# A change to a kernel

A Trainium2 kernel in raw Bass. Each change is traced through the code before it is run; then its result is given, and at the end why.

## The inputs

From the reference program:

~~~python
D_MODEL = 1024
BATCH = 1
SEQ = 128
DEPTH = 2
DEC_BATCH = 1
DEC_SEQ = 256
PAST_LEN = 128
GRID_W = 64
HEAD_DIM = 64
A_HEADS = 4
A_KV = 2
WINDOW = 128
B_HEADS = 4
B_KV = 2
Q_BLOCK = 128
ROPE_THETA = 10000.0
ROPE_QUARTER = HEAD_DIM // 4
SSM_HEADS = 8
SSM_HEAD_DIM = 64
D_SSM = SSM_HEADS * SSM_HEAD_DIM
SSM_GROUPS = 2
SSM_STATE = 64
CONV_W = 3
CHUNK = 128
XBC_DIM = D_SSM + 2 * SSM_GROUPS * SSM_STATE
D_MIX = A_HEADS * HEAD_DIM + B_HEADS * HEAD_DIM + D_SSM
IN_SIZES = (A_HEADS * HEAD_DIM, A_KV * HEAD_DIM, A_KV * HEAD_DIM,
            B_HEADS * HEAD_DIM, B_KV * HEAD_DIM, B_KV * HEAD_DIM,
            D_SSM, XBC_DIM, 2 * SSM_HEADS)
D_IN = (A_HEADS + 2 * A_KV + B_HEADS + 2 * B_KV) * HEAD_DIM + D_SSM + XBC_DIM + 2 * SSM_HEADS
N_EGROUPS = 4
EXPERTS_PER_GROUP = 4
N_EXPERTS = N_EGROUPS * EXPERTS_PER_GROUP
TOP_K_IN_GROUP = 2
D_EXPERT = 256
EPS = 1e-6
kernel_name = 'hymba_prefix_diffusion_step'
f32 = jnp.float32
~~~

The reference program's inputs, by name, type and shape:

~~~text
x_prompt: float32 [1, 128, 1024]
x_sample: float32 [1, 256, 1024]
cache_a_k: float32 [1, 2, 128, 2, 64]
cache_a_v: float32 [1, 2, 128, 2, 64]
cache_b_k: float32 [1, 2, 128, 2, 64]
cache_b_v: float32 [1, 2, 128, 2, 64]
state_ssm_fwd: float32 [1, 2, 8, 64, 64]
state_ssm_bwd: float32 [1, 2, 8, 64, 64]
c: float32 [1, 1024]
c_ctx: float32 [1024]
norm1_g: float32 [2, 1024]
norm2_g: float32 [2, 1024]
final_norm_g: float32 [1024]
w_ada: float32 [2, 1024, 6144]
b_ada: float32 [2, 6144]
w_in: float32 [2, 1024, 2320]
a_sink: float32 [2, 4]
q_norm_g: float32 [2, 64]
k_norm_g: float32 [2, 64]
conv_w: float32 [2, 3, 768]
conv_b: float32 [2, 768]
dt_bias: float32 [2, 2, 8]
a_log: float32 [2, 2, 8]
d_skip: float32 [2, 8]
ssm_norm_g: float32 [2, 512]
w_out: float32 [2, 1024, 1024]
w_router_group: float32 [2, 1024, 4]
b_router_group: float32 [2, 4]
w_router_expert: float32 [2, 1024, 16]
b_router_expert: float32 [2, 16]
w_gate: float32 [2, 16, 1024, 256]
w_up: float32 [2, 16, 1024, 256]
w_down: float32 [2, 16, 256, 1024]
~~~

## The kernel

This version passes the check below. Parts that the changes do not touch are left out, as marked.

~~~python
from contextlib import ExitStack
import numpy as np
import concourse.bass as bass
from concourse import mybir
from concourse.alu_op_type import AluOpType as ALU
ACT = mybir.ActivationFunctionType
F32 = mybir.dt.float32
F32R = mybir.dt.float32r
BF16 = mybir.dt.bfloat16
I32 = mybir.dt.int32
AX = mybir.AxisListType
P = 128
DEPTH, D, SEQ, DEC = 2, 1024, 128, 256
KD = D // P
TILES = (SEQ + DEC) // P
TOK = TILES * P
HD = 64
NH, NKV = 4, 2
SH, SG, DS = 8, 2, 512
XBC, DT = 768, 16
DT_PAD = 32
D_IN = 2320
OFF_B, OFF_Z, OFF_XBC, OFF_DT = 512, 1024, 1536, 2304
NG, EPG, FE = 4, 4, 256
NE = NG * EPG
EPS = 1e-6
SCALE = HD ** -0.5
# ... lines 28 to 33 left out
PARTS = 6
# ... lines 35 to 39 left out
N_PROW = 92
T_DTB, T_AL, T_DSK, T_SINK, T_BG, T_BE, T_GQK = 0, 16, 32, 40, 44, 48, 64
N_TAB = T_GQK + 6 * HD
# ... lines 43 to 45 left out
R_PICK = R_EIGHT + DT
N_PCOL = R_PICK + 2 * (NG + NE)
AT_TAB = 0
AT_WR = AT_TAB + DEPTH * N_TAB
# ... lines 50 to 65 left out
    key = np.arange(DEC)[None, :]
# ... lines 67 to 90 left out
def parameters(i):
    t = np.zeros((P, N_PARAMS), np.float32)
    tab = t[:, AT_TAB:AT_WR].reshape(P, DEPTH, N_TAB)
# ... lines 94 to 98 left out
        for name, at in (("dt_bias", T_DTB), ("a_log", T_AL), ("d_skip", T_DSK), ("a_sink", T_SINK),
                         ("b_router_group", T_BG), ("b_router_expert", T_BE)):
# ... lines 101 to 114 left out
BLOCKS = [(m, t) for m in range(TILES) for t in range(2)]
HEADS = [(m, t, kv, i) for m, t in BLOCKS for i in range(2) for kv in range(NKV)]
PAIRS = len(HEADS) // 2
# ... lines 118 to 167 left out
def layer_steps(l):
# ... lines 169 to 182 left out
    at = heads.index(("scores", 2))
    heads[at:at] = [("ssm_off", 1)]
    at = heads.index(("scores", 3))
    heads[at:at] = [("ssm_off", 2)]
    at = heads.index(("scale", PAIRS - 1)) + 1
    heads[at:at] = [("wsplit", 0)]
    at = heads.index(("scores", 2))
# ... lines 190 to 209 left out
    at = experts.index(("combine",))
    experts[at:at] = ahead[4:]
    if ahead:
        at = experts.index(("weights", 0))
        experts[at:at] = [("ada_turn", l + 1, 0)]
    if l + 1 in ROUNDED:
        at = experts.index(("turn_hid", 0, NE - 1))
# ... lines 217 to 219 left out
def build(nc, a, a_out):
# ... lines 221 to 263 left out
        return key[0] in ("w_hi", "h_hi")
# ... lines 265 to 269 left out
    for n, key in enumerate(pieces):
        if key in late:
# ... lines 272 to 279 left out
        if key in held_by:
# ... lines 281 to 283 left out
        elif key in [("ada", x, 1, k) for x in ROUNDED for k in (2, 3)]:
# ... lines 285 to 294 left out
        for n, key in enumerate(more_pieces):
            key = (key[0], l, *key[1:])
            place[key], in_slot[key] = more_slots[n % len(more_slots)], n // len(more_slots) + 1
    with ExitStack() as ctx:
        def sb(name, shape, dt=F32, c=ctx):
            return c.enter_context(nc.sbuf_tensor(name, shape, dt))[:]
# ... lines 301 to 307 left out
                n[0] += 1
                return n[0]
            return more
        xT = sb("xT", [P, KD, TOK])
# ... lines 312 to 318 stand in the diff
            ring_r = sb("ring_r", [P, RING, PIECE], F32R, c=shared)
        with ExitStack() as shared:
            sb("ring_front", [P, KD * TOK + H_AT * PIECE], c=shared)
            hT_hi = sb("hT_hi", [P, KD, TOK], F32R, c=shared)
# ... lines 323 to 328 left out
        tab = par[:, AT_TAB:AT_WR].rearrange("p (l n) -> p l n", l=DEPTH)
# ... lines 330 to 337 left out
        amul = sb("amul", [P, DEPTH, 2, KD, 2])
        eps_col = sb("eps_col", [P, 1])
        sides = sb("sides", [P, 2, P], F32R)
        ones = sb("ones", [P, P])
# ... lines 342 to 348 stand in the diff
        def c_(name, n=P):
            return const[:, C_AT[name]:C_AT[name] + n]
        mix = ExitStack()
        with mix:
            row = sb("row", [P, TILES, 1024], c=mix)
            with ExitStack() as after_gate:
                m_hi = sb("m_hi", [P, 4, TOK], F32R, c=after_gate)
            z = sb("z", [P, TILES, DS], c=mix)
            with ExitStack() as after_scan:
                o_lo = sb("o_lo", [P, 4, TOK], F32R, c=after_scan)
            xbc = sb("xbc", [P, 6, TOK], c=mix)
            with ExitStack() as after_scores:
                o_hi = sb("o_hi", [P, 4, TOK], F32R, c=after_scores)
            with ExitStack() as ahead_of_qk:
                w_hi0 = sb("w_hi0", [P, PIECE], F32R, c=ahead_of_qk)
            qkT = sb("qkT", [P, 6, TOK], c=mix)
            with ExitStack() as ahead_of_state:
# ... lines 366 to 373 left out
            dtd = sb("dtd", [P, TILES, SH], c=mix)
            skip = sb("skip", [P, TILES, SH], c=mix)
            cbd = sb("cbd", [P, 32], c=mix)[:, 0:2]
            with ExitStack() as shared_late:
                pT = sb("pT", [P, 2, NKV, 3, 2, P], c=shared_late)
                oT = sb("oT", [P, 4, TOK], c=shared_late)
            with ExitStack() as ahead_of_masks:
                h_f = sb("h_f", [P, KD, TOK], c=ahead_of_masks)
            ud = sb("ud", [P, 2, 2, SH, P], F32R, c=mix)
            da_hi = sb("da_hi", [P, TILES, DT], F32R, c=mix)
            da_lo = sb("da_lo", [P, TILES, DT], c=mix)
            mm = sb("mm", [P, SH, P], c=mix)
            cbw = sb("cbw", [P, SH, P], c=mix)
            hin = sb("hin", [P, 2, 2 * P], c=mix)
            tmp = sb("tmp", [P, 3, DS], c=mix)
            stout = sb("stout", [P, 2, 4, HD], c=mix)
            dts = sb("dts", [P, TILES, DT], c=mix)
# ... lines 391 to 399 stand in the diff
        with moe:
            splits.append(sb("split2", [P, 2, PIECE], F32R, c=moe))
            h_hi = sb("h_hi", [P, TILES, KD, P], F32R, c=moe)
            h_lo = sb("h_lo", [P, TILES, KD, P], F32R, c=moe)
            sel = sb("sel", [P, TILES, NG, P], F32R, c=moe)
            with ExitStack() as ahead_of_gather:
# ... lines 406 to 408 left out
            with ExitStack() as ahead_of_gather:
# ... lines 410 to 444 left out
        const_in, pcol_in, par_in = (sem(n) for n in ("const_in", "pcol_in", "par_in"))
        x_in = [sem(f"x_in{half}") for half in range(2)]
        dve_step, act_step, pool_step = (sem(n) for n in ("dve_step", "act_step", "pool_step"))
# ... lines 448 to 450 left out
        setup_act, setup_dve = sem("setup_act"), sem("setup_dve")
        sig, per = {}, {}
        dve_steps, act_steps, pool_steps = counter(), counter(), counter()
# ... lines 454 to 460 stand in the diff
        more_full = [[sem(f"more{l}_bank{b}_full") for b in range(7)] for l in range(DEPTH)]
        more_read = [[sem(f"more{l}_bank{b}_read") for b in range(8)] for l in range(DEPTH)]
        more_ring = [{b: sem(f"more{l}_ring{b}_full") for b in more_slots} for l in range(DEPTH)]
        more_units = [sem(f"more{l}_units_spent") for l in range(DEPTH)]
        more_sig = [{n: sem(f"more{l}_{n}") for n in ("sel", "sgl", "yhi", "whi", "wlo", "hthi", "sq", "fold")} for l in range(DEPTH)]
# ... lines 466 to 470 left out
        more_fills, more_reads = [[0] * 8 for _ in range(DEPTH)], [[0] * 8 for _ in range(DEPTH)]
        more_units_count = [counter() for _ in range(DEPTH)]
# ... lines 473 to 478 left out
        def fill(key, b=None):
# ... lines 480 to 492 left out
        def bank(key):
            return psum[:, uses[key][0], :]
        def filled(key):
            return full_sem(key), 1
        def full(key):
            return full_sem(key), uses[key][1]
        def was_read(key):
            return read_sem(key), 1
# ... lines 501 to 523 left out
        def in_hi(l, name):
            return sig["in_hi"], per["in_hi"] * l + IN_HI[l][name]
        def in_lo(l, name):
# ... lines 527 to 556 left out
        def _(pe):
            ident = c_("ident")
            def ada(l, t, k):
# ... lines 560 to 568 left out
                if k == KD - 1:
                    last.then_inc(*filled(key))
# ... lines 571 to 573 left out
            def ada_turn(l, t):
# ... lines 575 to 578 left out
                last.then_inc(*filled(("adaT", l, t)))
            def keep(key, n, b):
                pe.wait_ge(*fill(key, b))
                for i in range(n):
                    last = pe.matmul(bank(key), ident_b, mask_b.rearrange("p b k -> p (b k)"), start=True, stop=True,
                                     skip_group_check=True)
                    if i == n - 2:
                        last.then_inc(*filled(key))
                last.then_inc(*was_read(key))
            def sums(l, n):
# ... lines 589 to 596 left out
                last.then_inc(*filled(key))
# ... lines 598 to 600 left out
            def first(j):
# ... lines 602 to 609 left out
                last.then_inc(*filled(key))
                used_with(key, key)
            def first_turn(j):
# ... lines 613 to 615 left out
                for i in range(2):
                    last = pe.matmul(psum[:, 7, 2 * i:2 * i + 2], ada_rows[:, i * P:(i + 1) * P], pcol[:, R_QUADS:R_QUADS + 2],
                                     start=True, stop=True, skip_group_check=True)
                last.then_inc(*filled(key))
# ... lines 620 to 622 left out
            def dt_rows(l):
                pe.wait_ge(*taken(("dtT", l)))
                pe.wait_ge(*fill(("dt", l), uses["dtT", l][0]))
                dst = bank(("dt", l))[:, TOK:TOK + TILES * DT]
                for m in range(TILES):
# ... lines 628 to 633 stand in the diff
                pe.wait_ge(sig["shift_wr"], per["shift_wr"] * l + 1)
                pe.wait_ge(*fill(key, 5))
                dst = bank(key)
                pe.matmul(dst[:, 0:n], ones, shift_sum.rearrange("p j n -> p (j n)"), start=True, stop=True, skip_group_check=True)
                for j in range(2):
                    last = pe.transpose(dst[0:96, (1 + j) * P:(2 + j) * P], shift_in[:, j, :].bitcast(F32), ident)
                last.then_inc(*filled(key))
            def router(l, c):
# ... lines 642 to 646 left out
                pe.matmul(dst[:, 0:TOK], wr_x[:, c, :, :].rearrange("p b n -> p (b n)"), x_hi[:, c % 2, :], start=(c == 0),
                          stop=(c == KD - 1), skip_group_check=True)
                last = pe.matmul(dst[0:64, 0:TOK], wr_x[:, c, 0:2, :].rearrange("p b n -> p (b n)"), x_lo[:, c % 2, :], start=False,
                                 stop=(c == KD - 1), skip_group_check=True)
                last.then_inc(*(filled(key) if c == KD - 1 else (sig["routed"], 1)))
            def moe(l, kind, arg):
                if kind == "weights":
# ... lines 654 to 663 left out
                    last.then_inc(*filled(("cwT", l, p)))
                    for g in range(NG):
# ... lines 666 to 669 left out
                        last.then_inc(*filled(("selT", l, p, g)))
# ... lines 671 to 676 left out
                    last.then_inc(*filled(("cwg", l, p)))
                elif kind == "gather":
# ... lines 679 to 681 left out
                    for n in range(KD * arg[1], KD * (arg[1] + 1)):
# ... lines 683 to 697 left out
                        last.then_inc(*filled(("xg", l, p, t, i)))
# ... lines 699 to 771 left out
            for l in range(DEPTH):
                for step in STEPS[l]:
# ... lines 774 to 782 left out
                    elif kind == "xbc":
# ... lines 784 to 786 left out
                        for i in range(KD // 2):
# ... lines 788 to 792 left out
                            for kk in range(2):
# ... lines 794 to 807 left out
                                if k % 4 == 3:
                                    for q in range(4):
                                        at = k - 3 + q
# ... lines 811 to 879 left out
                    elif kind == "turn_qk":
# ... lines 881 to 884 left out
                        for t in range(2):
                            pe.wait_ge(*fill(("qkT", l, m, t)))
                            dst = bank(("qkT", l, m, t))
                            for i in range(3):
                                at = t * OFF_B + i * P
                                last = pe.transpose(dst[:, i * P:(i + 1) * P], row[:, m, at:at + P], ident)
                            last.then_inc(*filled(("qkT", l, m, t)))
                    elif kind == "ssm_in":
# ... lines 893 to 903 left out
                        for g in range(2):
# ... lines 905 to 909 left out
                            last.then_inc(*filled(("bg1" if g else "bg", l, m)))
                        if m == 0:
# ... lines 912 to 919 left out
                            last.then_inc(*filled(("cum", l)))
                    elif kind == "seg":
# ... lines 922 to 924 left out
                        for g in range(2):
                            pe.wait_ge(*fill(("seg", l, m, g)))
# ... lines 927 to 932 left out
                            last.then_inc(*filled(("seg", l, m, g)))
                    elif kind == "ssm_y":
                        m = arg[0]
                        for g in range(2):
                            pe.wait_ge(*taken(("seg", l, m, g)))
# ... lines 938 to 945 left out
                        last.then_inc(*filled(("ydiag", l, m)))
# ... lines 947 to 962 left out
                        last.then_inc(*filled(("state", l, m)))
                    elif kind == "ssm_off":
# ... lines 965 to 967 left out
                        for g in range(2):
# ... lines 969 to 974 left out
                                                 src[g * 64:g * 64 + 64, :], start=True, stop=True)
                            last.then_inc(*filled(("yoff", l, m, g)))
                    elif kind == "scores":
# ... lines 978 to 983 stand in the diff
                                    pe.wait_ge(*taken(("qkT", l, mq, tq)))
                        m, t, _, i = HEADS[2 * v]
                        for kv in range(NKV):
                            pe.wait_ge(*fill(("scores", l, 2 * v + kv)))
                        dsts = [bank(("scores", l, 2 * v + kv)) for kv in range(NKV)]
                        half = [slice(kv * 64, kv * 64 + 64) for kv in range(NKV)]
                        keys = slice(0, P) if m == 0 else slice(P, TOK)
                        width = P if m == 0 else DEC
# ... lines 992 to 999 stand in the diff
                                                 ckT[half[kv], l, t, :], start=False, stop=True,
                                                 skip_group_check=True)
                                if t == 1:
                                    last.then_inc(*filled(("scores", l, 2 * v + kv)))
# ... lines 1004 to 1012 stand in the diff
                        for u in (2 * v, 2 * v + 1):
# ... lines 1014 to 1020 stand in the diff
                        m, t = BLOCKS[b]
                        for u in range(4 * b, 4 * b + 4):
                            pe.wait_ge(*taken(("turn", l, u)))
                        pe.wait_ge(*fill(("values", l, b)))
                        dst = bank(("values", l, b))
                        chunks = 1 if m == 0 else 3
                        for c in range(chunks):
                            for kv in range(NKV):
                                at = t * OFF_B + 384 + kv * HD
                                v = row[:, 0 if m == 0 else 1 + c, at:at + HD] if c < 2 else \
                                    cv[:, l, t, kv * HD:(kv + 1) * HD]
                                last = pe.matmul(dst[kv * 64:kv * 64 + 64, 0:2 * P], v,
                                                 pT[:, b % 2, kv, c, :, :].rearrange("p i q -> p (i q)"),
                                                 start=(c == 0), stop=(c == chunks - 1))
                        last.then_inc(*filled(("values", l, b)))
                    elif kind == "turn_mix":
                        pe.wait_ge(sig["yn"], per["yn"] * l + 1)
                        for c in range(4, KD):
                            pe.wait_ge(*fill(("mix", l, c)))
# ... lines 1040 to 1042 left out
                            last.then_inc(*filled(("mix", l, c)))
                    elif kind == "wout":
                        for n, (half, part) in enumerate(OUT_UNITS):
                            pe.wait_ge(sig["mlo"], per["mlo"] * l + n + 1)
                            if half == 0:
                                if part:
                                    for k in range(4, KD):
                                        pe.wait_ge(*taken(("mix", l, k)))
                                else:
                                    pe.wait_ge(sig["olo"], per["olo"] * l + 1)
                            hi, lo = out_parts(n)
                            a_hi, a_lo = (m_hi, m_lo) if part else (o_hi, o_lo)
                            for c in range(4 * half, 4 * half + 4):
# ... lines 1056 to 1064 left out
                                if not part:
                                    last.then_inc(*filled(("wout", l, c)))
# ... lines 1067 to 1084 left out
                    elif kind == "hshift":
# ... lines 1086 to 1088 left out
                        pe.matmul(bank(("hrow", l, m, half)), std_r[0:96, m * P:(m + 1) * P],
                                  blk[0:96, 1 if m else 0, 4 * half:4 * half + 4, :].rearrange("p c n -> p (c n)"), start=False,
                                  stop=True, skip_group_check=True).then_inc(*filled(("hrow", l, m, half)))
# ... lines 1092 to 1099 left out
                    elif kind == "logits":
# ... lines 1101 to 1104 left out
                        for m in range(TILES):
                            at = R_PICK + (n if m else 0)
# ... lines 1107 to 1140 left out
        def _(sp):
# ... lines 1142 to 1144 left out
            def load(key):
                dst = slot(key)
                kind, l, at = key[0], key[1], key[2:]
# ... lines 1148 to 1214 left out
        def _(act):
# ... lines 1216 to 1250 left out
            def masked_rest(m):
                for d, tri in enumerate(("incl_f", "incl_b")):
                    for h in range(SH):
                        ins = act.activation(ud[:, 1, d, h, :], c_(tri), ACT.Copy,
                                             scale=da_lo[:, m, SH * d + h:SH * d + h + 1])
# ... lines 1256 to 1286 left out
            def norm(l, n):
# ... lines 1288 to 1300 left out
                for c in range(KD):
                    act.wait_ge(sig["hx"], per["hx"] * (l - 1) + (1, 2, 3, 3, 4, 4, 4, 4)[c])
                    for j, part in ((0, slice(0, P)), (1, slice(P, TOK))):
                        ins = act.activation(hT_hi[:, c, part], hT[:, c, part], ACT.Identity, scale=amul[:, l, 0, c, j:j + 1],
                                             bias=mods[:, l, SH1 + c, j:j + 1])
# ... lines 1306 to 1363 left out
            for l in range(DEPTH):
                for step in STEPS[l]:
# ... lines 1366 to 1399 left out
                    elif kind == "h_split":
# ... lines 1401 to 1406 left out
                        act.copy(hT_hi[:, part, :], hT[:, part, :]).then_inc(sig["in_hi"], 1)
                    elif kind == "xbc":
                        if l == 0:
                            act.wait_ge(par_in, 16)
                            act.activation(a_exp, tab[:, :, T_AL:T_AL + DT], ACT.Exp).then_inc(setup_act, 1)
                        def middle_tap(c):
# ... lines 1413 to 1416 left out
                            act.activation(xbc[:, c, :], bank(key)[:, 0:TOK], ACT.Identity, scale=cw, bias=cb).then_inc(sig["conv"], 1)
# ... lines 1418 to 1423 left out
                        act.activation(dtw[:, 2, :], dtw[:, 1, :], ACT.Ln, bias=one_col).then_inc(sig["dt_r"], 1)
# ... lines 1425 to 1438 left out
                    elif kind == "rows":
# ... lines 1440 to 1446 left out
                        if g == 2:
                            act.copy(z[:, m, :], src).then_inc(*was_read(key))
                            continue
                        act.copy(row[:, m, g * 512:g * 512 + 256].rearrange("p (b a d) -> p a b d", a=2, b=2),
                                 src[:, 0:256].rearrange("p (a b d) -> p a b d", a=2, b=2))
                        act.copy(row[:, m, g * 512 + 256:(g + 1) * 512], src[:, 256:512]).then_inc(*was_read(key))
                    elif kind == "prep":
                        m = arg[0]
                        act.wait_ge(sig["bss"], per["bss"] * l + m + 1)
                        act.activation(nrm[:, 8:14], nrm[:, 0:6], ACT.Ln, bias=eps_col, scale=1.0 / HD).then_inc(act_step, 1)
                        act.wait_ge(act_step, act_steps())
                        act.activation(nrm[:, 16:22], nrm[:, 8:14], ACT.Exp, scale=-0.5).then_inc(sig["brs"], 1)
                    elif kind == "turn_qk":
                        m = arg[0]
                        for t in range(2):
# ... lines 1462 to 1468 stand in the diff
                        act.wait_ge(*full(key))
                        src = bank(key)
                        if m:
                            act.wait_ge(sig["xd"], per["xd"] * l + m)
                            act.wait_ge(*full(("ydiag", l, m - 1)))
                        act.copy(xs, src).then_inc(*was_read(key))
                        if m:
                            act.wait_ge(*taken(("seg", l, m - 1, 1)))
                        else:
# ... lines 1478 to 1480 left out
                            act.activation(ex.rearrange("p k d m h -> p (k d m h)"), src, ACT.Exp).then_inc(*was_read(key))
                        act.wait_ge(sig["dtd"], per["dtd"] * l + 1)
                        for h in range(SH):
                            ins = act.activation(cbw[:, h, :], c_("incl_f"), ACT.Identity, scale=dtd[:, m, h:h + 1],
                                                 bias=dts[:, m, SH + h:SH + h + 1])
                        ins.then_inc(sig["wb"], 1)
                    elif kind == "seg":
                        m = arg[0]
                        for g in range(2):
                            act.wait_ge(*full(("seg", l, m, g)))
                            src = bank(("seg", l, m, g))
                            act.activation(src, src, ACT.Exp).then_inc(sig["seg"], 1)
                    elif kind == "ssm_y":
                        if arg[0] == 0:
# ... lines 1495 to 1497 left out
                            act.copy(stout.rearrange("p a b n -> p (a b n)"), src).then_inc(*was_read(key))
                    elif kind == "silu_z":
                        for m in range(TILES):
                            act.wait_ge(*taken(("row", l, m, 2)))
                        act.activation(z, z, ACT.Silu).then_inc(sig["zs"], 1)
                        act.preload_act_table_set("natural_log_exp_and_others")
# ... lines 1504 to 1510 stand in the diff
                            act.wait_ge(*full(key))
# ... lines 1512 to 1522 stand in the diff
                            m, _, kv, i = HEADS[u]
                            b, chunks = u // 4, 1 if m == 0 else 3
                            key = ("turn", l, u)
# ... lines 1526 to 1529 left out
                            act.copy(pT[:, b % 2, kv, 0:chunks, i, :],
                                     src[:, 0:chunks * P].rearrange("p (c k) -> p c k", k=P)).then_inc(*was_read(key))
                    elif kind == "gate_norm":
                        act.wait_ge(sig["yz"], per["yz"] * l + 1)
                        for m in range(TILES):
                            ins = act.activation(tmp[:, m, :], y[:, m, :], ACT.Square, accum_out=nrm[:, 24 + m:25 + m])
                        ins.then_inc(act_step, 1)
                        act.wait_ge(act_step, act_steps())
                        act.activation(nrm[:, 27:30], nrm[:, 24:27], ACT.Ln, bias=eps_col, scale=1.0 / DS).then_inc(act_step, 1)
                        act.wait_ge(act_step, act_steps())
                        act.activation(nrm[:, 27:30], nrm[:, 27:30], ACT.Exp, scale=-0.5).then_inc(sig["yrs"], 1)
                    elif kind == "turn_mix":
                        for c in range(4, KD):
# ... lines 1543 to 1546 left out
                            act.activation(m_hi[:, c - 4, :], src[:, 0:TOK], ACT.Copy, scale=g).then_inc(sig["mixhi"], 1)
                    elif kind == "wsplit":
                        if arg[0]:
                            for b in range(len(BLOCKS)):
                                act.wait_ge(*taken(("values", l, b)))
                            act.copy(o_hi, oT).then_inc(sig["ohi"], 1)
# ... lines 1553 to 1557 left out
                    elif kind == "token":
                        key = ("token", l)
                        act.wait_ge(*full(key))
                        act.copy(rtok, bank(key)[:, 0:TILES]).then_inc(*was_read(key))
                    elif kind == "shares":
                        act.wait_ge(sig["top"], per["top"] * l + 1)
                        act.activation(rt[:, 2, :, :], rt[:, 2, :, :], ACT.Exp).then_inc(sig["shares"], 1)
# ... lines 1565 to 1571 left out
                    elif kind == "combine":
                        act.wait_ge(sig["top"], per["top"] * l + 2)
                        act.activation(rt[:, 3, :, 0:1], rt[:, 3, :, 0:1], ACT.Exp).then_inc(sig["shares"], 1)
# ... lines 1575 to 1589 left out
        def _(dve):
            tt, ts, stt = dve.tensor_tensor, dve.tensor_scalar, dve.scalar_tensor_tensor
            dve.memset(eps_col, EPS)
            dve.memset(one_col, 1.0)
            dve.memset(ones, 1.0).then_inc(setup_dve, 1)
# ... lines 1595 to 1597 left out
            ts(small[:, 0:16], small[:, 0:16], 1.0, None, ALU.add).then_inc(dve_step, 1)
# ... lines 1599 to 1603 left out
            def ada(l, t):
# ... lines 1605 to 1607 left out
                bias = pcol[:, l * N_PROW + R_BADA + 16 * t:l * N_PROW + R_BADA + 16 * (t + 1)]
# ... lines 1609 to 1628 left out
            def first(j):
# ... lines 1630 to 1632 left out
                bias = pcol[:, R_BADA:R_BADA + 2 * KD].rearrange("p (i c) -> p c i", i=2)[:, j, :]
                mod = mods[:, 0, 0:2 * KD, :].rearrange("p (i c) j -> p c i j", i=2)[:, j, :, :]
                tt(mod, src, bias.unsqueeze(2).to_broadcast((P, 2, 2)), ALU.add).then_inc(*was_read(key))
# ... lines 1636 to 1639 left out
            def norm(l, n):
# ... lines 1641 to 1643 left out
                else:
                    dve.wait_ge(sig["rstd"], l + 1 - sum(1 for x in ROUNDED if x < l))
# ... lines 1646 to 1655 left out
                def parts_of(c):
# ... lines 1657 to 1663 left out
                    tt(hT_lo[:, c, :], h_f[:, c, :], hT_hi[:, c, :].bitcast(F32), ALU.subtract).then_inc(sig["hx_lo"], 1)
# ... lines 1665 to 1679 left out
                for c0, c1 in ((0, 1), (1, KD)):
# ... lines 1681 to 1687 left out
                    for c in range(c0, c1):
                        first(c)
                        for j, part in ((0, slice(0, P)), (1, slice(P, TOK))):
                            ins = ts(hT[:, c, part], hT[:, c, part], amul[:, l, n, c, j:j + 1],
                                     mods[:, l, SH1 + c, j:j + 1], ALU.mult, ALU.add)
# ... lines 1693 to 1698 left out
            def tables():
                dve.wait_ge(const_in, 16)
                dve.tensor_copy(ident_b, c_("ident"))
                dve.tensor_copy(sides[:, 0, :], c_("after"))
                dve.tensor_copy(sides[:, 1, :], c_("before"))
# ... lines 1704 to 1711 stand in the diff
                tt(lo, slot(("wout", l, n)), hi.bitcast(F32), ALU.subtract).then_inc(sig["mlo"], 1)
            def split_win(l, p):
                dve.wait_ge(*in_hi(l, f"w{p}"))
                tt(win_lo(l, p), slot(("win", l, p)), win_hi(l, p).bitcast(F32), ALU.subtract).then_inc(sig["in_lo"], 1)
            def x_rest_split(l, i):
                dve.wait_ge(*wx("wx_hi", l, i))
                tt(x_lo_of(l, i), x_of(l, i), wx_hi[:, i % 2, :, :].bitcast(F32), ALU.subtract).then_inc(sig["wx_lo"], 1)
            def split_h(l, i, c0, c1):
                dve.wait_ge(*in_hi(l, f"h{i}"))
                tt(hT_lo[:, c0:c1, :], hT[:, c0:c1, :], hT_hi[:, c0:c1, :].bitcast(F32), ALU.subtract).then_inc(sig["in_lo"], 1)
            def residual(key, c, l, gate):
                dve.wait_ge(*full(key))
                src = bank(key)
                for j, part in ((0, slice(0, P)), (1, slice(P, TOK))):
                    ins = stt(xT[:, c, part], src[:, part], mods[:, l, gate + c, j:j + 1], xT[:, c, part],
                              ALU.mult, ALU.add)
# ... lines 1728 to 1730 left out
            def x_rest(l, c):
# ... lines 1732 to 1734 left out
                tt(x_lo[:, c % 2, :], xT[:, c, :], x_hi[:, c % 2, :].bitcast(F32), ALU.subtract).then_inc(sig["rests"], 1)
            def shift_parts(l):
# ... lines 1737 to 1740 left out
                bias = tab[:, l, T_BG:T_BG + n]
# ... lines 1742 to 1763 left out
            def first_of(out, eq, scratch, mi):
                iota4 = c_("iota", 4).unsqueeze(1).to_broadcast((P, TILES, 4))
                stt(scratch, eq, -100.0, iota4, ALU.mult, ALU.add).then_inc(dve_step, 1)
                dve.wait_ge(dve_step, dve_steps())
                dve.tensor_reduce(mi, scratch, AX.X, ALU.min).then_inc(dve_step, 1)
# ... lines 1769 to 1823 left out
            for l in range(DEPTH):
                for step in STEPS[l]:
# ... lines 1826 to 1847 left out
                    elif kind == "xbc":
# ... lines 1849 to 1869 left out
                        bias = tab[:, l, T_DTB:T_DTB + DT].unsqueeze(1).to_broadcast((P, TILES, DT))
# ... lines 1871 to 1928 left out
                    elif kind == "ssm_in":
# ... lines 1930 to 1938 left out
                        for g in range(2):
                            ins = stt(tmp[:, g, 0:P], both[g][:, P:2 * P], 1.0, c_("ident"), ALU.mult, ALU.mult,
                                      accum_out=cbd[:, g:g + 1])
# ... lines 1942 to 1947 left out
                        ins.then_inc(sig["skip"], 1)
                        dve.wait_ge(sig["wb"], per["wb"] * l + m + 1)
# ... lines 1950 to 1955 left out
                    elif kind == "seg":
# ... lines 1957 to 1959 left out
                        for g in range(2):
                            key = ("seg", l, m, g)
                            dve.wait_ge(sig["seg"], per["seg"] * l + 2 * m + g + 1)
                            src = psum[:, uses[key][0], :].rearrange("p (h t) -> p h t", h=4)
                            tt(mm[:, 4 * g:4 * g + 4, :], src, cbw[:, 4 * g:4 * g + 4, :], ALU.mult).then_inc(*was_read(key))
                    elif kind == "ssm_y":
# ... lines 1966 to 1970 left out
                        tt(y[:, m, :], src, yx, ALU.add).then_inc(*was_read(key))
                        if m:
# ... lines 1973 to 1985 left out
                            tt(hin[:, d, :], src[:, 0:256], hin[:, d, :], ALU.add).then_inc(*was_read(key))
                    elif kind == "ssm_off":
# ... lines 1988 to 1997 left out
                        dve.wait_ge(*taken(("yoff", l, m, 1)))
                        ym = y[:, m, :].rearrange("p (g n) -> p g n", g=2)
                        for d in range(2):
                            tt(ym, ym, tmp[:, 0:2, d * 256:(d + 1) * 256], ALU.add).then_inc(dve_step, 1)
# ... lines 2002 to 2040 stand in the diff
                        m, t = BLOCKS[b]
                        key = ("values", l, b)
                        dve.wait_ge(*full(key))
# ... lines 2044 to 2046 left out
                    elif kind == "wsplit":
                        if arg[0]:
                            dve.wait_ge(sig["ohi"], per["ohi"] * l + 1)
                            tt(o_lo, oT, o_hi.bitcast(F32), ALU.subtract).then_inc(sig["olo"], 1)
                        out_lo(l, arg[0])
                    elif kind == "turn_mix":
                        for c in range(4, KD):
                            key = ("mix", l, c)
                            dve.wait_ge(sig["mixhi"], per["mixhi"] * l + c - 3)
                            dve.wait_ge(*full(key))
                            g = pcol[:, l * N_PROW + R_SG + c - 4:l * N_PROW + R_SG + c - 3]
                            stt(m_lo[:, c - 4, :], bank(key)[:, 0:TOK], g, m_hi[:, c - 4, :].bitcast(F32),
                                ALU.mult, ALU.subtract).then_inc(*was_read(key))
                    elif kind == "gate":
                        dve.wait_ge(sig["zs"], per["zs"] * l + 1)
# ... lines 2062 to 2064 left out
                        if m == TILES - 1:
                            ins.then_inc(sig["yz"], 1)
                    elif kind == "gate_scale":
                        dve.wait_ge(sig["yrs"], per["yrs"] * l + 1)
                        for m in range(TILES):
                            ins = ts(y[:, m, :], y[:, m, :], nrm[:, 27 + m:28 + m], None, ALU.mult)
                        ins.then_inc(sig["yn"], 1)
                    elif kind == "wout":
                        dve.wait_ge(sig["olo"], per["olo"] * l + 1)
# ... lines 2074 to 2091 left out
                        dve.tensor_reduce(shift_sum, shift_wr, AX.X, ALU.add).then_inc(sig["shift_wr"], 1)
# ... lines 2093 to 2105 left out
                    elif kind == "raw":
# ... lines 2107 to 2112 left out
                        tt(std_r[64:96, :], std[64:96, :], std_r[64:96, :].bitcast(F32), ALU.subtract).then_inc(sig["rests"], 1)
# ... lines 2114 to 2220 left out
        def _(pool):
# ... lines 2222 to 2286 left out
~~~

## The check

Each version is built for the chip and then run in the instruction-level simulator with its race detector on. The run must end, and the outputs must be finite and agree with the reference within bounds. A version can fail by a data race, a semaphore race, a deadlock, NaN or inf, wrong values, a read of memory that it has not written, or a refusal by the build. The simulator fills memory that was never written with NaN and refuses most reads of bytes that still belong to an earlier tile.

## Change 1, to the kernel above

~~~diff
--- before.py
+++ after.py
@@ -312,7 +312,8 @@
         wx_hi = sb("wx_hi", [P, 2, 2, XBC], F32R)
         rstd = sb("rstd", [P, TOK])
         with ExitStack() as shared:
-            hT = sb("hT", [P, KD, TOK], c=shared)
+            h_space = sb("hT", [P, KD * TOK + 4], c=shared)
+            hT = h_space[:, 0:KD * TOK].rearrange("p (c t) -> p c t", c=KD)
             ring = sb("ring", [P, RING, PIECE], c=shared)
         with ExitStack() as shared:
             hT_lo = sb("hT_lo", [P, KD, TOK], F32R, c=shared)
@@ -342,7 +343,6 @@
         one_col = sb("one_col", [P, 1])
         ident_b = sb("ident_b", [P, P], BF16)
         mask_b = sb("mask_b", [P, 2, DEC], BF16)
-        nsink = sb("nsink", [P, DEPTH, NH])
         a_exp = sb("a_exp", [P, DEPTH, DT])
         small = sb("small", [P, 32])
         flag = sb("flag", [P, 24], I32)[:, 0:DEPTH]
@@ -391,9 +391,11 @@
             dav = sb("dav", [P, TILES, DT], c=mix)
             dtw = sb("dtw", [P, 6, TILES * DT], c=mix)
             ex = sb("ex", [P, 3, 2, TILES, SH], c=mix)
-            att = sb("att", [P, 6, len(HEADS)], c=mix)
+            att = sb("att", [P, 3, len(HEADS)], c=mix)
             nrm = sb("nrm", [P, 32], c=mix)
-            probs = hT
+            def probs(u, a, b):
+                at = u % 8 * TOK + min(u % 8, 4)
+                return h_space[:, at + a:at + b]
             yx = sb("yx", [P, DS], c=mix)
             sq = row.rearrange("p m n -> p (m n)").rearrange("p (c t) -> p c t", c=KD)
         moe = ExitStack()
@@ -454,7 +456,7 @@
         for name, n in (
                 ("sq", 2 * KD), ("fold", 2), ("rstd", 1), ("h", KD), ("hx", 4), ("hx_hi", KD), ("hx_lo", KD), ("wx_hi", KD // 2), ("wx_lo", KD // 2), ("wx_spent", 1), ("shift_wr", 1), ("scaled", 2 * KD), ("roots", 2), ("rests", KD + 1), ("routed", KD - 1), ("conv", 6), ("xbc_silu", 6), ("dt_na", 1), ("dt_u", 1),
                 ("dt_r", 1), ("da", 1), ("bss", 3), ("brs", 3), ("prep", 3), ("ud", 3), ("ud_lo", 3), ("da_lo", 1), ("xd", 3), ("yx", 3),
-                ("mhi", 4), ("mlo", 4), ("mixhi", 4), ("ohi", 1), ("olo", 1), ("wb", 3), ("dtd", 1), ("skip", 3), ("seg", 6), ("in_hi", PARTS + 2), ("in_lo", PARTS + 3), ("zs", 1), ("nb", PAIRS), ("es", PAIRS // 2), ("pn", PAIRS), ("yz", 1), ("yrs", 1), ("yn", 1),
+                ("mhi", 4), ("mlo", 4), ("mixhi", 4), ("ohi", 1), ("olo", 1), ("wb", 3), ("dtd", 1), ("skip", 3), ("seg", 6), ("in_hi", PARTS + 2), ("in_lo", PARTS + 3), ("zs", 1), ("nb", PAIRS), ("pn", PAIRS), ("yz", 1), ("yrs", 1), ("yn", 1),
                 ("flag", 1), ("top", 2), ("shares", 2), ("chosen", 2), ("hhi", 6),
                 ("sel", TILES), ("sgl", NE), ("yhi", 2 * NG), ("whi", 3 * NE), ("wlo", 3 * NE), ("hthi", NE)):
             sig[name], per[name] = sem(name), n
@@ -628,6 +630,12 @@
                     last = pe.matmul(dst[:, m * DT:(m + 1) * DT], tmp[:, 0, m * P:(m + 1) * P], pcol[:, R_EIGHT:R_EIGHT + DT],
                                      start=True, stop=True, skip_group_check=True)
                 last.then_inc(*filled(("dt", l)))
+            def sink(l, v, kv):
+                m, _, _, i = HEADS[2 * v]
+                w = P if m == 0 else TOK
+                at = T_SINK + 2 * kv + i
+                return pe.matmul(bank(("scores", l, 2 * v + kv))[:, w:w + 1], ones[0:1, :], tab[0:1, l, at:at + 1], start=False,
+                                 stop=True, skip_group_check=True)
             def shift(l):
                 key = ("shift", l)
                 n = 2 * (NG + NE)
@@ -978,6 +986,7 @@
                         v = arg[0]
                         if v == 0:
                             pe.wait_ge(setup_dve, 2)
+                            pe.wait_ge(par_in, 16)
                         if v in (0, 4):
                             for mq in (0,) if v == 0 else (1, 2):
                                 for tq in range(2):
@@ -992,8 +1001,11 @@
                         for kv in range(NKV):
                             last = pe.matmul(dsts[kv][:, 0:width], qkT[half[kv], 3 * t + i, m * P:(m + 1) * P],
                                              qkT[half[kv], 3 * t + 2, keys], start=True, stop=True)
-                            if m == 0:
+                            if m == 0 and t == 1:
                                 last.then_inc(*filled(("scores", l, 2 * v + kv)))
+                        if m == 0 and t == 0:
+                            for kv in range(NKV):
+                                sink(l, v, kv).then_inc(*filled(("scores", l, 2 * v + kv)))
                         if m:
                             for kv in range(NKV):
                                 last = pe.matmul(dsts[kv][:, DEC:TOK], qkT[half[kv], 3 * t + i, m * P:(m + 1) * P],
@@ -1004,9 +1016,10 @@
                             if t == 0:
                                 other = slice((2 - m) * P, (3 - m) * P)
                                 for kv in range(NKV):
-                                    last = pe.matmul(dsts[kv][:, other], ident_b, mask_b[:, m - 1, other], start=False,
-                                                     stop=True, skip_group_check=True)
-                                    last.then_inc(*filled(("scores", l, 2 * v + kv)))
+                                    pe.matmul(dsts[kv][:, other], ident_b, mask_b[:, m - 1, other], start=False,
+                                              stop=True, skip_group_check=True)
+                                for kv in range(NKV):
+                                    sink(l, v, kv).then_inc(*filled(("scores", l, 2 * v + kv)))
                     elif kind == "turn":
                         v = arg[0]
                         pe.wait_ge(sig["pn"], per["pn"] * l + v + 1)
@@ -1014,7 +1027,7 @@
                             pe.wait_ge(*fill(("turn", l, u)))
                             dst = bank(("turn", l, u))
                             for c in range(1 if HEADS[u][0] == 0 else 3):
-                                last = pe.transpose(dst[:, c * P:(c + 1) * P], probs[:, u % 8, c * P:(c + 1) * P], ident)
+                                last = pe.transpose(dst[:, c * P:(c + 1) * P], probs(u, c * P, (c + 1) * P), ident)
                             last.then_inc(*filled(("turn", l, u)))
                     elif kind == "values":
                         b = arg[0]
@@ -1462,7 +1475,8 @@
                             key = ("qkT", l, m, t)
                             act.wait_ge(*full(key))
                             src = bank(key)[:, 0:3 * P].rearrange("p (c t) -> p c t", c=3)
-                            act.copy(qkT[:, 3 * t:3 * t + 3, m * P:(m + 1) * P], src).then_inc(*was_read(key))
+                            act.activation(qkT[:, 3 * t:3 * t + 2, m * P:(m + 1) * P], src[:, 0:2, :], ACT.Copy, scale=SCALE)
+                            act.copy(qkT[:, 3 * t + 2, m * P:(m + 1) * P], src[:, 2, :]).then_inc(*was_read(key))
                     elif kind == "ssm_in":
                         m = arg[0]
                         key = ("xs", l, m)
@@ -1504,7 +1518,7 @@
                     elif kind == "scores":
                         v = arg[0]
                         m, t = HEADS[2 * v][0:2]
-                        w = P if m == 0 else TOK
+                        w = (P if m == 0 else TOK) + (t == 0)
                         act.wait_ge(sig["nb"], per["nb"] * l + v + 1)
                         for u in (2 * v, 2 * v + 1):
                             key = ("scores", l, u)
@@ -1512,11 +1526,8 @@
                             src = bank(key)
                             if u >= 8:
                                 act.wait_ge(*full(("turn", l, u - 8)))
-                            act.activation(probs[:, u % 8, 0:w], src[:, 0:w], ACT.Exp, bias=att[:, 1, u:u + 1],
-                                           scale=SCALE, accum_out=att[:, 2, u:u + 1]).then_inc(*was_read(key))
-                        if t == 0:
-                            act.activation(att[:, 3, 2 * v:2 * v + 2], att[:, 3, 2 * v:2 * v + 2], ACT.Exp)\
-                                .then_inc(sig["es"], 1)
+                            act.activation(probs(u, 0, w), src[:, 0:w], ACT.Exp, bias=att[:, 0, u:u + 1],
+                                           accum_out=att[:, 1, u:u + 1]).then_inc(*was_read(key))
                     elif kind == "turn":
                         v = arg[0]
                         for u in (2 * v, 2 * v + 1):
@@ -1704,8 +1715,6 @@
                 dve.tensor_copy(mask_b, const[:, C_MASK:C_MASK + 2 * DEC].rearrange("p (b k) -> p b k", b=2))\
                     .then_inc(setup_dve, 1)
                 dve.wait_ge(par_in, 16)
-                ts(nsink, tab[:, :, T_SINK:T_SINK + NH], -1.0, None, ALU.mult).then_inc(dve_step, 1)
-                dve.wait_ge(dve_step, dve_steps())
             def out_lo(l, n):
                 dve.wait_ge(sig["mhi"], per["mhi"] * l + n + 1)
                 hi, lo = splits[out_split(n)][:, 0, :], splits[out_split(n)][:, 1, :]
@@ -2002,39 +2011,24 @@
                             dve.wait_ge(dve_step, dve_steps())
                     elif kind == "scores":
                         v = arg[0]
-                        m, t, _, i = HEADS[2 * v]
-                        two = slice(2 * v, 2 * v + 2)
+                        m, t = HEADS[2 * v][0:2]
+                        w = (P if m == 0 else TOK) + (t == 0)
                         for u in (2 * v, 2 * v + 1):
                             dve.wait_ge(*full(("scores", l, u)))
                             src = bank(("scores", l, u))
-                            ins = dve.tensor_reduce(att[:, 0, u:u + 1], src[:, 0:P if m == 0 else TOK], AX.X, ALU.max,
-                                                    negate=True)
-                        ins.then_inc(dve_step, 1)
-                        dve.wait_ge(dve_step, dve_steps())
-                        if t == 0:
-                            sink = nsink[:, l, :].rearrange("p (v i) -> p i v", i=2)[:, i, :]
-                            stt(att[:, 1, two], att[:, 0, two], SCALE, sink, ALU.mult, ALU.min).then_inc(dve_step, 1)
-                            dve.wait_ge(dve_step, dve_steps())
-                            tt(att[:, 3, two], att[:, 1, two], sink, ALU.subtract).then_inc(sig["nb"], 1)
-                        else:
-                            ts(att[:, 1, two], att[:, 0, two], SCALE, None, ALU.mult).then_inc(sig["nb"], 1)
+                            ins = dve.tensor_reduce(att[:, 0, u:u + 1], src[:, 0:w], AX.X, ALU.max, negate=True)
+                        ins.then_inc(sig["nb"], 1)
                     elif kind == "scale":
                         v = arg[0]
-                        m, t = HEADS[2 * v][0:2]
+                        m = HEADS[2 * v][0]
                         two = slice(2 * v, 2 * v + 2)
                         w = P if m == 0 else TOK
                         for u in (2 * v, 2 * v + 1):
                             dve.wait_ge(*taken(("scores", l, u)))
-                        den = att[:, 2, two]
-                        if t == 0:
-                            dve.wait_ge(sig["es"], per["es"] * l + sum(1 for x in range(v + 1) if HEADS[2 * x][1] == 0))
-                            tt(att[:, 4, two], den, att[:, 3, two], ALU.add).then_inc(dve_step, 1)
-                            dve.wait_ge(dve_step, dve_steps())
-                            den = att[:, 4, two]
-                        dve.reciprocal(att[:, 5, two], den).then_inc(dve_step, 1)
+                        dve.reciprocal(att[:, 2, two], att[:, 1, two]).then_inc(dve_step, 1)
                         dve.wait_ge(dve_step, dve_steps())
                         for u in (2 * v, 2 * v + 1):
-                            ins = ts(probs[:, u % 8, 0:w], probs[:, u % 8, 0:w], att[:, 5, u:u + 1], None, ALU.mult)
+                            ins = ts(probs(u, 0, w), probs(u, 0, w), att[:, 2, u:u + 1], None, ALU.mult)
                         ins.then_inc(sig["pn"], 1)
                     elif kind == "values":
                         b = arg[0]
~~~

### Trace

1. The diff in order.
- `h_space` becomes `[P, KD*TOK + 4]`; `hT` is a view of its first 3072 columns, and `ring` follows it. `hT_lo`/`ring_r` and `ring_front`/`hT_hi` are unchanged.
- `nsink` is removed and `att` goes from 6 rows to 3.
- `probs` becomes a function over `h_space`.
- Semaphore `es` is removed.
- PE gains `sink`, a matmul into column `w` of a scores bank, and a wait on `par_in`. The increments of `filled(scores)` move onto it for t = 0.
- `turn` reads `probs(u, ...)`.
- ACT scales q by `SCALE` while leaving PSUM, and the Exp covers one more column when t = 0.
- DVE drops the `nsink` setup, the sink arithmetic and the `es` wait. The reciprocal reads `att[:,1]`.

2. Probability slots. `HEADS` gives four heads per block, so t = 0 has u % 8 in 0..3 and t = 1 has 4..7. Slot 0 is columns 0..385, slot 1 is 385..770, slot 3 is 1155..1540. Slot 4 starts at 4*384+4 = 1540, and slot 7 covers 2692..3076. The tensor has 3076 columns, so nothing overlaps or runs out. For u = 8, `act.wait_ge(*full(("turn", l, u - 8)))` still guards slot 0; u = 23 waits on turn 15 for slot 7.

3. The sink matmul. `ones[0:1,:]` and `tab[0:1,l,at:at+1]` are fp32 in SBUF starting at partition 0, K = 1, M = 128, N = 1. The output column is 128 or 384, inside a bank of 512. Does `start=False` add to stale data? The first score matmul has `start=True`, and the Trainium skill's PSUM page states that such a matmul clears the written bits of the whole bank over the quadrants it writes. All four quadrants are written, and nothing else printed writes column `w`, so the sink overwrites there. `T_SINK + 2*kv + i` is the head order of the removed `"p (v i) -> p i v"`.

4. Are the operands of `sink` ready? `ones` is set before the first `setup_dve` increment and PE waits for 2. `tab` comes by DMA, and the new `pe.wait_ge(par_in, 16)` covers it. Row 0 replaces a per-partition copy of the sink; the filling lines of `parameters` are partly left out, but each partition used the same head's value before.

5. Filled counts. For m = 0, t = 0 each key is incremented once by `sink`; for m = 0, t = 1 once by the score matmul; for m > 0, t = 0 once by `sink`, with the mask matmul's increment gone; for m > 0, t = 1 once in the cache loop. Matmuls complete in program order, as the TensorE page has it, so the sink's increment covers the earlier ones.

6. Softmax arithmetic. q is scaled by 0.125 exactly, and k and `ckT` are not scaled. The masks are no longer multiplied by 0.125; a negative mask only gets stronger. The maximum over `w` columns includes the sink, `att[:,0]` holds its negative, and Exp with that bias sums the sink into `att[:,1]`. The old denominator added the same term separately. Scaling over 128 or 384 columns leaves the sink column out, and `turn` does not read it.

7. Waits that left. `es` ordered `att[:,3]`, which no longer exists. `nb` now follows the two reductions directly; ACT waits for it before reading the bias. `taken(scores)` orders `accum_out` before the reciprocal, and a `dve_step` wait orders the reciprocal before its use. The two q/k ACT writes end with one increment on the second; ACT's queue is strict FIFO, and the `row` copies use the same form with a PE transpose behind them. The `tables` removal takes its increment and its wait together.

8. Addresses in the shared area. Take its base as column 0. `ring` used to start at 3072; it now starts at 3076 at the earliest (16 bytes later, more if the allocator pads). In the second scope, `hT_lo = sb("hT_lo", [P, KD, TOK], F32R, ...)` is still 3072 columns, so `ring_r` starts at 3072. Does anything make the two rings equal again? No printed line does: both are `[P, RING, PIECE]` from different starts. So `ring_r` slot s covers 3072+s*PIECE to 3072+(s+1)*PIECE, and `ring` slot s covers 3076+s*PIECE onward. The first four columns of `ring_r` slot s are the last four of `ring` slot s−1.

9. The third scope has the same shift. `ring_front` is `KD*TOK + H_AT*PIECE` columns, so `hT_hi` starts at 3072+H_AT*PIECE, while `ring` slot H_AT starts four columns later. The last four columns of `ring` slot H_AT−1 are now the first four of `hT_hi`.

10. Who uses these? `split_win` writes `win_lo(l, p)` from `slot(("win", l, p))` and `win_hi(l, p)`, and `split_h` reads `hT_hi`. ACT writes `hT_hi[:, c, part]` on `hx` waits. The definitions of `slot`, `win_lo` and `win_hi` and the load waits are left out; `ring_r` exists as the rounded view over ring slots, and `w_hi`/`h_hi` are keys in the piece placement.

11. Follow one trip. Piece n−1 sits in slot s−1 and piece n in slot s. When piece n−1 is released, the SP queue reloads slot s−1. That DMA writes `ring` slot s−1 to its end, including four columns of `ring_r` slot s. A wait per slot release says nothing about PE having finished the rounded part of piece n. Likewise, a DVE or ACT write to `ring_r` slot s lands on the raw tail of slot s−1, which another engine or DMA may still use. Beside `hT_hi`, a load of slot H_AT−1 hits columns 0..3 of chunk 0, which PE reads. Per-slot semaphores cannot order these.

12. Slot 7 of `probs` also ends at 3076 and so touches the first four columns of `ring_r` slot 0. Whether a rounded piece is live there during scores is in left-out lines. The permanent reservation after the three scopes is left out too; if it is 3072 + RING*PIECE columns, the last raw slot spills into what follows.

13. Weighing. The sink, the softmax and the probability slots hold. The shifted ring against the unshifted rounded views does not: neighbouring slots share at least 16 bytes under separate semaphores. An unordered DMA write against an engine access should be reported as a race before outputs are compared; corrupted weights or activations would be the next symptom. The unprinted slot map keeps some doubt. The forecast is a data race.

Verdict before the run: it fails with a data race (chance of passing: 27 in 100).

### Result

The version failed with a data race.

~~~text
RaceCondition: Single-core race (core 0)
WRITE(ring_r) without proper synchronization with prior op READ(ring) which is PE instruction #120, but this WRITE is only synchronized with PE instructions through #109.
Prior Instruction I-223 :  PE Matmult out=[dt.float32@psum_set+396800:[[4096, 32], [1, 256]]] in=[dt.float32@ring_set+12032:[[16384, 128], [1, 256]], dt.float32@silu_c_set+224:[[256, 128], [1, 32]]] start_tensor_calc=False stop_tensor_calc=True tile_size=(128, 32) tile_position=(0, 96)  update:S[bank7_full]++1
Current Instruction I-12026 : DVE TensorTensor wait:S[in_hi]>=1 out=[dt.float32r@ring_r_set+12288:[[16384, 128], [1, 2048]]] in=[dt.float32@ring_set+12288:[[16384, 128], [1, 2048]], dt.float32@w_hi0_set:[[2048, 128], [1, 2048]]] op=AluOpType.subtract  update:S[in_lo]++1
~~~

## Trying a fix

Step 11 found it. The write I-12026 starts at `ring_r_set+12288`, slot 6 of 2048 columns; PE matmul I-223 (#120) reads `ring_set+12032`, the last 256 columns of slot 5. DVE is synchronized only through #109. Step 9's `hT_hi` shift needs the same cure.

~~~diff
--- before.py
+++ after.py
@@ -313,6 +313,8 @@
         rstd = sb("rstd", [P, TOK])
         with ExitStack() as shared:
-            h_space = sb("hT", [P, KD * TOK + 4], c=shared)
-            hT = h_space[:, 0:KD * TOK].rearrange("p (c t) -> p c t", c=KD)
+            h_space = sb("h_space", [P, KD * TOK + 4], c=shared)
+        sb("h_pad", [P, 4])
+        with ExitStack() as shared:
+            hT = sb("hT", [P, KD, TOK], c=shared)
             ring = sb("ring", [P, RING, PIECE], c=shared)
         with ExitStack() as shared:
~~~

The four extra columns now lie permanently before the area, so `ring`, `ring_r`, `ring_front` and `hT_hi` regain their common offsets, and slot 7 of `probs` ends no later than `hT`. Any left-out reservation keeps its size. `h_pad` takes 16 bytes where `nsink` freed 32. The risks are `probs` slots 0 to 3 straddling `hT` chunks under left-out waits, and a numerical fault hidden until now. Both look smaller than the cured fault. Chance of passing: 83 in 100.

The patched version passed the check.

The pass confirms that the reported overlap is gone and that the sink and softmax run within bounds; the patched version was not run on a chip. The patch cures the fault by moving addresses and adds no wait. It gives up no part of the change, only `h_pad` held permanently. Widening `hT_lo` and `ring_front` by four columns each is another place to mend, but it was not run, and a reservation in the left-out lines might have to grow as well. The `hT_hi` overlap was never reported, so its cure rests on the arithmetic. The fix text is wrong to count slot 0 among those that straddle chunks of `hT`: without allocator padding, slot 0 lies over `h_pad` and chunk 0 only, slots 1 to 3 each cross a chunk boundary, and slots 4 to 7 coincide with chunks 4 to 7.

## Why change 1 failed

Slots of views laid over one area are disjoint only while the views start at the same byte. Before the change `hT` and `hT_lo` were both 3072 columns wide, so both rings started together and a write to one slot never reached its neighbour; no wait between the two was needed. Padding by the allocator would only widen the overlap. The shared bytes are real and the accesses unordered, so a chip could be harmed too; whether this pair would meet in time is not run.

The trace in hindsight. The forecast before the run was right. Step 8 decided it, and step 11 gave the reported form: "a DVE or ACT write to `ring_r` slot s lands on the raw tail of slot s−1", here s = 6. The exact counts of four columns in steps 8 to 12 assume that the allocator does not pad, which the printed code does not settle. Steps 10 to 12 rested partly on the left-out slot map. The result settles that a rounded write does meet an unordered raw read; the reload race in step 11, the `hT_hi` overlap in step 9 and both spills in step 12 were not reported. The patched version has none of the ring, `hT_hi` or slot 7 overlaps. Its pass in the simulator also bears out the sink, softmax and semaphore counts of steps 3 to 7, which it keeps.

To carry over. When a tensor in one of several scopes laid over the same SBUF space changes size, recompute the start of each later tensor in every such scope. Views meant to coincide slot by slot must still start at the same byte, since per-slot semaphores do not order neighbouring slots.
